# A change to a kernel

A Trainium2 kernel in Tile for eight cores. Each change is traced through the code before it is run; then its result is given, and at the end why.

## The inputs

From the reference program:

~~~python
D_MODEL = 1024
BATCH = 1
SEQ = 2048
DEPTH = 1
HEAD_DIM = 64
N_HEADS_A = 8
N_KV_A = 2
N_HEADS_B = 8
D_A = N_HEADS_A * HEAD_DIM
D_KV_A = N_KV_A * HEAD_DIM
D_B = N_HEADS_B * HEAD_DIM
D_MIX = D_A + D_B
D_IN = D_A + 2 * D_KV_A + 3 * D_B
D_FF = 4 * D_MODEL
D_PLE = 256
GRID_W = 64
ROPE_THETA = 10000.0
ROPE_HALF = HEAD_DIM // 2
Q_BLOCK = 128
DILATED_PATTERNS = ((128, 1), (512, 4), (2048, 16))
N_BUCKETS = 32
MAX_DISTANCE = 1024
EPS = 1e-6
NEG_BIG = -1e30
kernel_name = "hymba_axial_gqa_dilated_swa_encoder_layer"
_drawn_inputs = setup_float32
def setup_float32(seed: int = 0) -> dict:
    key = jax.random.key(0)
    ks = jax.random.split(key, 20)
    nrm = lambda k, shape, scale: jax.random.normal(k, shape, jnp.float32) * scale
    gain = lambda k, shape: 1.0 + 0.05 * jax.random.normal(k, shape, jnp.float32)
    return {
        "x": nrm(ks[0], (BATCH, SEQ, D_MODEL), 1.0),
        "p": nrm(ks[1], (DEPTH, BATCH, SEQ, D_PLE), 1.0),
        "w_in": nrm(ks[2], (DEPTH, D_MODEL, D_IN), D_MODEL ** -0.5),
        "g_attn_pre": gain(ks[3], (DEPTH, D_MODEL)),
        "g_q": gain(ks[4], (DEPTH, HEAD_DIM)),
        "g_k": gain(ks[5], (DEPTH, HEAD_DIM)),
        "g_out_a": gain(ks[6], (DEPTH, D_A)),
        "g_out_b": gain(ks[7], (DEPTH, D_B)),
        "w_out": nrm(ks[8], (DEPTH, D_MIX, D_MODEL), D_MIX ** -0.5),
        "g_attn_post": gain(ks[9], (DEPTH, D_MODEL)),
        "rel_bias": nrm(ks[10], (N_BUCKETS, N_HEADS_B), 0.5),
        "g_mlp_pre": gain(ks[11], (DEPTH, D_MODEL)),
        "w_ff1": nrm(ks[12], (DEPTH, D_MODEL, D_FF), D_MODEL ** -0.5),
        "w_ff2": nrm(ks[13], (DEPTH, D_FF, D_MODEL), D_FF ** -0.5),
        "g_mlp_post": gain(ks[14], (DEPTH, D_MODEL)),
        "g_ple": gain(ks[15], (DEPTH, D_MODEL)),
        "w_ple_gate": nrm(ks[16], (DEPTH, D_MODEL, D_MODEL), D_MODEL ** -0.5),
        "w_ple_proj": nrm(ks[17], (DEPTH, D_PLE, D_MODEL), D_PLE ** -0.5),
    }
def setup_float32(seed=0):
    import zlib
    import numpy as np
    out = dict(_drawn_inputs(seed))
    spreads = {}
    factors = {'g_ple': 23.875}
    for name, (base, spread) in spreads.items():
        noise = np.random.default_rng([zlib.crc32(name.encode()), seed]).standard_normal(out[name].shape)
        drawn = base * np.exp(spread * noise) if base else spread * noise
        out[name] = __import__('jax').numpy.asarray(drawn.astype(out[name].dtype))
    for name, factor in factors.items():
        out[name] = (out[name] * factor).astype(out[name].dtype)
    return out
def setup_inputs():
    return {k: jnp.asarray(v).astype(jnp.bfloat16) for k, v in setup_float32(0).items()}
~~~

## The kernel

This version passes the check below.

~~~python
import contextlib
import math
import ml_dtypes
import numpy as np
import concourse.bass as bass
from concourse import mybir
BF = mybir.dt.bfloat16
F32 = mybir.dt.float32
ACT = mybir.ActivationFunctionType
ALU = mybir.AluOpType
AX = mybir.AxisListType
GROUPS = [list(range(8))]
EPS = 1e-6
def input_shard_spec():
    own = ("core_a", "core_b", "hbm")
    return {"x": (None, own, None), "p": (None, None, own, None)}
def _bucket(rel):
    rel = np.asarray(rel)
    n = np.abs(rel)
    f = np.float32
    large = 8 + (
        np.log(np.maximum(n, 8).astype(f) / f(8)) / f(math.log(1024 / 8)) * f(8)
    ).astype(np.int32)
    large = np.minimum(large, 15)
    return np.where(rel > 0, 16, 0) + np.where(n < 8, n, large)
def _bias_select():
    sel = np.zeros((32, 1024), np.float32)
    def put(col, d, w):
        if w:
            sel[_bucket(d), col] = w
    for i in range(383):
        d = 191 - i
        if abs(d) <= 64:
            put(i, d, 1 + (d % 4 == 0) + (d % 16 == 0))
        if 16 < abs(d) <= 64:
            put(384 + i, 4 * d, 1 + (d % 4 == 0))
    for i in range(255):
        d = 127 - i
        if 16 < abs(d) <= 64:
            put(768 + i, 16 * d, 1)
    return sel
def _rope():
    t = np.arange(2048)
    inv = (10000.0 ** (-np.arange(16, dtype=np.float32) / 16)).astype(np.float32)
    ang = np.concatenate(
        [(t // 64)[:, None] * inv, (t % 64)[:, None] * inv], axis=-1
    ).astype(np.float32)
    tab = 8 * np.concatenate([np.cos(ang), np.sin(ang)], -1)
    tab = tab.reshape(16, 128, 64).transpose(1, 0, 2).reshape(128, 1024)
    return np.ascontiguousarray(tab).astype(ml_dtypes.bfloat16)
def kernel(tc, ins, outs):
    nc = tc.nc
    out = outs[0]
    x = ins["x"]
    dve, act, gps, pe, sp = nc.vector, nc.scalar, nc.gpsimd, nc.tensor, nc.sync
    c_ident = nc.inline_tensor(np.eye(128).astype(ml_dtypes.bfloat16), name="c_ident")
    c_sel = nc.inline_tensor(_bias_select().astype(ml_dtypes.bfloat16), name="c_sel")
    c_rope = nc.inline_tensor(_rope(), name="c_rope")
    act.preload_act_table_set("natural_log_exp_and_others")
    T2 = range(2)
    with contextlib.ExitStack() as es:
        es.enter_context(tc.manual_schedule())
        const = es.enter_context(tc.tile_pool(name="const", bufs=1))
        ps = es.enter_context(tc.psum_pool(name="ps", bufs=1))
        dram = es.enter_context(tc.tile_pool(name="dram", bufs=1, space=bass.MemoryType.DRAM))
        small = es.enter_context(tc.tile_pool(name="small", bufs=4))
        ffw = es.enter_context(tc.tile_pool(name="ffw", bufs=1))
        def bank(tag, shape, dtype=F32):
            return ps.tile(shape, dtype, tag=tag, name=tag, bufs=1)
        def unit(shape, dtype=F32):
            return ps.tile(shape, dtype, tag="u", name="u", bufs=2)
        def w16(name):
            return ffw.tile([128, 8, 1024], BF, tag="w16", name=name, bufs=5)
        es_att = contextlib.ExitStack()
        att = es_att.enter_context(tc.tile_pool(name="att", bufs=1, side="right"))
        es_proj = contextlib.ExitStack()
        early = es_proj.enter_context(tc.tile_pool(name="early", bufs=1))
        work = es_proj.enter_context(tc.tile_pool(name="work", bufs=2))
        w_in = ins["w_in"][0].rearrange("(k p) c -> p k c", p=128)
        xo = const.tile([128, 2, 1024], BF, name="xo")
        for t in T2:
            sp.dma_start(out=xo[:, t, :], in_=x[0, 128 * t : 128 * t + 128, :])
        w_kv = early.tile([128, 8, 256], BF, name="w_kv")
        sp.dma_start(out=w_kv[:], in_=w_in[:, :, 512:768])
        gcol = const.tile([128, 3, 8], BF, name="gcol")
        act.dma_start(out=gcol[:, 2], in_=ins["g_attn_pre"][0].rearrange("(k p) -> p k", p=128))
        ident = const.tile([128, 128], BF, name="ident")
        act.dma_start(out=ident[:], in_=c_ident[:, :])
        pid = sp.partition_id()
        kvh = pid // 4
        gqk = early.tile([128, 2, 64], BF, name="gqk")
        act.dma_start(out=gqk[:, 0], in_=ins["g_q"][0].partition_broadcast(128))
        act.dma_start(out=gqk[:, 1], in_=ins["g_k"][0].partition_broadcast(128))
        rown = early.tile([128, 2, 64], BF, name="rown")
        sp.dma_start(out=rown[:].rearrange("p t c -> p (t c)"), in_=c_rope[:, bass.ds(pid * 128, 128)])
        w_sb = early.tile([128, 8, 256], BF, name="w_sb")
        cols = [pid * 64, pid * 64 + 1792, pid * 64 + 768, pid * 64 + 1280]
        for j in T2:
            sp.dma_start(out=w_sb[:, :, j * 64 : j * 64 + 64], in_=w_in[:, :, bass.ds(cols[j], 64)])
        rope = early.tile([128, 16, 64], BF, name="rope")
        sp.dma_start(out=rope[:].rearrange("p t c -> p (t c)"), in_=c_rope[:, :])
        idle = early.tile([128, 512], BF, name="idle")
        dve.memset(idle[:], 0.0)
        def warm(n, cols):
            o = bank("b", [128, 512])
            for _ in range(n):
                pe.matmul(o[:, 0:cols], lhsT=idle[:, 0:128], rhs=idle[:, 0:cols], start=True, stop=True)
        warm(10, 512)
        eps1 = const.tile([128, 2], F32, name="eps1")
        dve.memset(eps1[:, 0:1], EPS)
        dve.memset(eps1[:, 1:2], 64 * EPS)
        mhalf = const.tile([128, 1], F32, name="mhalf")
        dve.memset(mhalf[:], -0.5)
        def rsqrt(dst, src, bias):
            act.activation(out=dst, in_=src, func=ACT.Ln, bias=bias)
            act.activation(out=dst, in_=dst, func=ACT.Exp, scale=-0.5)
        ka = att.tile([128, 2048], BF, name="ka")
        kbz = att.tile([128, 2048], BF, name="kbz")
        qkb = att.tile([128, 2048], BF, name="qkb")
        va = att.tile([128, 16, 66], BF, name="va")
        vb = att.tile([128, 16, 66], BF, name="vb")
        gps.memset(ka[64:128, :], 0.0)
        dve.memset(kbz[64:128, :], 0.0)
        dve.memset(vb[:, :, 64:66], 1.0)
        gpre = const.tile([128, 8], F32, name="gpre")
        dve.tensor_copy(out=gpre[:], in_=gcol[:, 2])
        def rope_tables(eng, t1, t2, src, which, n):
            g = gqk[:, which : which + 1, :]
            for h in T2:
                eng.tensor_mul(
                    out=t1[:, :, 32 * h : 32 * h + 32], in0=src[:, :, 0:32],
                    in1=g[:, :, 32 * h : 32 * h + 32].to_broadcast([128, n, 32]),
                )
            eng.tensor_mul(
                out=t2[:, :, 0:32], in0=src[:, :, 32:64], in1=gneg[:, which : which + 1, :].to_broadcast([128, n, 32])
            )
            eng.tensor_mul(out=t2[:, :, 32:64], in0=src[:, :, 32:64], in1=g[:, :, 0:32].to_broadcast([128, n, 32]))
        def norm_rope(v, t1, t2, shape, tag):
            sq = work.tile([128, *shape, 64], BF, name="sq" + tag)
            dve.tensor_mul(out=sq[:], in0=v, in1=v)
            s2 = small.tile([128, *shape], F32, name="s2" + tag)
            dve.tensor_reduce(out=s2[:], in_=sq[:], axis=AX.X, op=ALU.add)
            sf = s2[:].rearrange("p a b -> p (a b)") if len(shape) == 2 else s2[:]
            rsqrt(sf, sf, eps1[:, 1:2])
            a = work.tile([128, *shape, 64], BF, name="ra" + tag)
            b = work.tile([128, *shape, 64], BF, name="rb" + tag)
            e = (slice(None),) * (1 + len(shape))
            lo, hi = (*e, slice(0, 32)), (*e, slice(32, 64))
            dve.tensor_mul(out=a[:], in0=v, in1=t1)
            dve.tensor_mul(out=b[lo], in0=v[hi], in1=t2[lo])
            dve.tensor_mul(out=b[hi], in0=v[lo], in1=t2[hi])
            dve.tensor_add(out=a[:], in0=a[:], in1=b[:])
            dve.tensor_mul(out=v, in0=a[:], in1=s2[:].unsqueeze(len(shape) + 1).to_broadcast([128, *shape, 64]))
        xT_own = [[early.tile([128, 4, 128], BF, name=f"xT_own{t}{e}") for e in T2] for t in T2]
        xT_all = [[early.tile([128, 8, 4, 128], BF, name=f"xT_all{t}{e}") for e in T2] for t in T2]
        kv_own = early.tile([128, 520], BF, name="kv_own")
        kv_all = early.tile([128, 8, 520], BF, name="kv_all")
        dve.memset(kv_own[:, 256:520].rearrange("p (h t c) -> p t h c", h=2, t=2)[:, :, :, 64:66], 1.0)
        kv = bank("a", [128, 2, 256])
        cc = es_proj.enter_context(
            tc.collective(
                replica_groups=GROUPS, shared_outs=[*(e[:] for t in xT_all for e in t), kv_all[:]], sems=5
            )
        )
        def gather_x(t, e):
            dst = xT_all[t][e][:].rearrange("p r k c -> p r (k c)")
            sem = cc.sems[2 * t + e]
            inc = cc.remote_dma_broadcast_einops(
                dst, xT_own[t][e][:].rearrange("p k c -> p (k c)"), remote_sem=sem, repeat="R p f -> S p R f"
            )
            cc.wait_inc(sem, inc, acquire=[dst])
        xn, tps = [], []
        for t in T2:
            xn.append(work.tile([128, 1024], BF, name="xn"))
            ss = small.tile([128, 1], F32, name="ss")
            act.activation(out=xn[t][:], in_=xo[:, t, :], func=ACT.Square, scale=1 / 32, accum_out=ss[:])
            rsqrt(ss[:], ss[:], eps1[:, 0:1])
            dve.tensor_scalar_mul(xn[t][:], xo[:, t, :], ss[:])
        gneg = early.tile([128, 2, 32], BF, name="gneg")
        dve.tensor_scalar_mul(gneg[:], gqk[:, :, 32:64], -1.0)
        tk = early.tile([128, 2, 2, 64], BF, name="tk")
        rope_tables(dve, tk[:, 0], tk[:, 1], rown[:], 1, 2)
        t1q = early.tile([128, 16, 64], BF, name="t1q")
        t2q = early.tile([128, 16, 64], BF, name="t2q")
        for t in T2:
            tps.append([unit([128, 4, 128], BF) if t else bank("cd"[e], [128, 4, 128], BF) for e in T2])
            for k in range(8):
                pe.transpose(tps[t][k // 4][:, k % 4, :], xn[t][:, k * 128 : k * 128 + 128], ident[:])
            dve.tensor_tensor(
                out=xT_own[t][0][:], in0=tps[t][0][:], in1=gpre[:, 0:4].unsqueeze(2).to_broadcast([128, 4, 128]),
                op=ALU.mult,
            )
            for k in range(4):
                act.activation(
                    out=xT_own[t][1][:, k], in_=tps[t][1][:, k], func=ACT.Copy, scale=gpre[:, 4 + k : 5 + k]
                )
            if t == 0:
                gather_x(0, 0)
                gather_x(0, 1)
        for t in T2:
            for k in range(8):
                pe.matmul(
                    kv[:, t, :], lhsT=xT_own[t][k // 4][:, k % 4, :], rhs=w_kv[:, k, :], start=k == 0, stop=k == 7
                )
        passed = dram.tile([1, 2], BF, name="passed")
        sp.dma_start(out=passed[:], in_=xT_own[1][1][0:1, 0, 0:2])
        for j in (2, 3):
            sp.dma_start(out=w_sb[:, :, j * 64 : j * 64 + 64], in_=w_in[:, :, bass.ds(cols[j], 64)])
        rb = early.tile([32, 1], BF, name="rb")
        sp.dma_start(out=rb[:], in_=ins["rel_bias"][:, bass.ds(pid, 1)])
        sel = early.tile([32, 1024], BF, name="sel")
        sp.dma_start(out=sel[:], in_=c_sel[:, :])
        warm(8, 512)
        rope_tables(dve, t1q[:], t2q[:], rope[:], 0, 16)
        kvs = work.tile([128, 2, 2, 64], BF, name="kvs", bufs=1)
        dve.tensor_copy(
            out=kvs[:].rearrange("p h t c -> p t h c"), in_=kv[:, :, 0:128].rearrange("p t (h c) -> p t h c", h=2)
        )
        act.copy(
            out=kv_own[:, 256:520].rearrange("p (h t c) -> p t h c", h=2, t=2)[:, :, :, 0:64],
            in_=kv[:, :, 128:256].rearrange("p t (h c) -> p t h c", h=2),
        )
        norm_rope(
            kvs[:], tk[:, 0].unsqueeze(1).to_broadcast([128, 2, 2, 64]),
            tk[:, 1].unsqueeze(1).to_broadcast([128, 2, 2, 64]), [2, 2], "k",
        )
        tkk = bank("b", [128, 2, 128], BF)
        for hh in T2:
            pe.transpose(tkk[:, hh, :], kvs[:, hh].rearrange("p t c -> p (t c)"), ident[:])
        dve.tensor_copy(out=kv_own[:, 0:256].rearrange("p (t c) -> p t c", t=2), in_=tkk[:])
        inc = cc.remote_dma_broadcast_einops(kv_all[:], kv_own[:], remote_sem=cc.sems[4], repeat="R p f -> S p R f")
        cc.wait_inc(cc.sems[4], inc, acquire=[kv_all[:]])
        gather_x(1, 0)
        gather_x(1, 1)
        for t in T2:
            sp.dma_start(
                out=ka[0:64, :].rearrange("p (r t c) -> t p r c", r=8, t=2)[t],
                in_=kv_all[64 * t : 64 * t + 64, :, bass.ds(kvh * 128, 128)],
            )
        sp.dma_start(
            out=va[:].rearrange("p (r t) c -> p r (t c)", t=2), in_=kv_all[:, :, bass.ds(kvh * 132 + 256, 132)]
        )
        ys = [const.tile([128, 8, 128], BF, name=f"ys{t}") for t in T2]
        yr = [const.tile([128, 8, 128], BF, name=f"yr{t}") for t in T2]
        vdram = dram.tile([2048, 66], BF, name="vdram")
        vdv = vdram[:].rearrange("(r t p) c -> t p r c", t=2, p=128)
        def project(g, tags):
            t, r0 = g // 2, 4 * (g % 2)
            xt = xT_all[t]
            tiles = slice(2 * r0 + t, 2 * r0 + t + 7, 2)
            st = {}
            def natural(k):
                if k == 0:
                    st["pq"] = bank(tags[0], [128, 4, 128])
                for j in range(4):
                    pe.matmul(
                        st["pq"][:, j, :], lhsT=xt[k // 4][:, r0 + j, k % 4, :], rhs=w_sb[:, k, 0:128],
                        start=k == 0 and j == 0, stop=False, skip_group_check=True,
                    )
                if k == 7:
                    qd = st["qd"] = work.tile([128, 4, 128], BF, name="qd")
                    dve.tensor_copy(out=qd[:, :, 0:64], in_=st["pq"][:, :, 0:64])
                    act.copy(out=qd[:, :, 64:128], in_=st["pq"][:, :, 64:128])
                    gps.tensor_copy(out=vb[:, tiles, 0:64], in_=qd[:, :, 64:128])
                    sp.dma_start(out=vdv[t][:, r0 : r0 + 4, :], in_=vb[:, tiles, :])
                    norm_rope(qd[:, :, 0:64], t1q[:, tiles], t2q[:, tiles], [4], "q")
            def transposed_proj(k):
                if k == 0:
                    st["pb"] = bank("a", [128, 4, 128])
                pe.matmul(
                    st["pb"][:].rearrange("p r c -> p (r c)"), lhsT=w_sb[:, k, 128:256],
                    rhs=xt[k // 4][:, r0 : r0 + 4, k % 4, :], start=k == 0, stop=k == 7,
                )
                if k == 7:
                    cols = qkb[:].rearrange("p (r t c) -> t p r c", r=8, t=2)[t][:, r0 : r0 + 4, :]
                    dve.tensor_copy(out=cols, in_=st["pb"][:])
                    sp.dma_start(
                        out=kbz[0:64, :].rearrange("p (r t c) -> t p r c", r=8, t=2)[t][:, r0 : r0 + 4, :],
                        in_=cols[64:128],
                    )
            def queries():
                tq = bank(tags[1], [128, 4, 128], BF)
                for j in range(4):
                    pe.transpose(tq[:, j, :], st["qd"][:, j, :], ident[:])
                qas[g] = att.tile([128, 4, 128], BF, name="qa", bufs=4)
                dve.tensor_copy(out=qas[g][:], in_=tq[:])
            return (
                [lambda k=k: natural(k) for k in range(8)], [lambda k=k: transposed_proj(k) for k in range(8)], [queries]
            )
        LAG = 2
        pipe = []
        def step(scores, weights, *fill):
            scores()
            pipe.append(weights)
            if len(pipe) > LAG:
                pipe.pop(0)()
            for f in fill:
                f()
        def drain(*fill):
            pipe.pop(0)()
            for f in fill:
                f()
        def mixer_a(g):
            t, r0 = g // 2, 4 * (g % 2)
            st = {}
            def scores(kp):
                s = unit([128, 2, 512])
                for e in T2:
                    j = 2 * kp + e
                    pe.matmul(
                        s[:, e, :], lhsT=ka[:, 128 * j : 128 * j + 128],
                        rhs=qas[g][:].rearrange("p a c -> p (a c)"), start=True, stop=True,
                    )
                st[kp] = att.tile([128, 2, 512], BF, name="pt", bufs=3)
                act.activation(out=st[kp][:], in_=s[:], func=ACT.Exp, scale=0.125)
            def weights(kp):
                if kp == 0:
                    st["o"] = bank("cd"[g % 2], [128, 4, 66])
                oa = st["o"]
                for e in T2:
                    j = 2 * kp + e
                    for i in range(4):
                        pe.matmul(
                            oa[:, i, 0:65], lhsT=st[kp][:, e, 128 * i : 128 * i + 128], rhs=va[:, j, 0:65],
                            start=j == 0 and i == 0, stop=False, skip_group_check=True,
                        )
                if kp == 7:
                    rd = small.tile([128, 4], F32, name="rda")
                    dve.reciprocal(out=rd[:], in_=oa[:, :, 64])
                    dve.tensor_mul(
                        out=ys[t][:, r0 : r0 + 4, 0:64], in0=oa[:, :, 0:64],
                        in1=rd[:].unsqueeze(2).to_broadcast([128, 4, 64]),
                    )
            return [((lambda k=k: scores(k)), (lambda k=k: weights(k))) for k in range(8)]
        qas = [None] * 4
        p0, p1, p2, p3 = project(0, "bc"), project(1, "dc"), project(2, "bd"), project(3, "bb")
        for f in p0[0] + p0[1] + p1[0] + p0[2] + p1[1] + p1[2]:
            f()
        eb = early.tile([32, 1], BF, name="eb")
        act.activation(out=eb[:], in_=rb[:], func=ACT.Exp)
        mrow = early.tile([128, 1024], BF, name="mrow")
        for hh in T2:
            mp = bank("cd"[hh], [128, 512])
            pe.matmul(
                mp[:], lhsT=eb[:].to_broadcast([32, 128]), rhs=sel[:, hh * 512 : hh * 512 + 512],
                start=True, stop=True,
            )
            dve.tensor_copy(out=mrow[:, hh * 512 : hh * 512 + 512], in_=mp[:])
        mdram = dram.tile([128, 1024], BF, name="mdram")
        sp.dma_start(out=mdram[:], in_=mrow[:])
        m1 = att.tile([128, 4, 256], BF, name="m1")
        m2 = att.tile([128, 4, 256], BF, name="m2")
        m3 = att.tile([128, 128], BF, name="m3")
        md = mdram[:]
        sp.dma_start(out=m1[:], in_=bass.AP(md.tensor, md.offset + 127, [[1023, 128], [0, 4], [1, 256]]))
        sp.dma_start(out=m2[:], in_=bass.AP(md.tensor, md.offset + 384 + 127, [[1023, 128], [0, 4], [1, 256]]))
        sp.dma_start(out=m3[:], in_=bass.AP(md.tensor, md.offset + 768 + 127, [[1023, 128], [1, 128]]))
        w_out = w16("w_out")
        wo = ins["w_out"][0]
        sp.dma_start(out=w_out[0:64], in_=wo[0:512, :].rearrange("(h p) d -> p h d", p=64))
        sp.dma_start(out=w_out[64:128], in_=wo[512:1024, :].rearrange("(h p) d -> p h d", p=64))
        f1 = ins["w_ff1"][0].rearrange("(k p) f -> p k f", p=128)
        w_ff1 = []
        def load_ff1(c):
            w_ff1.append(w16("w_ff1"))
            for e in T2:
                sp.dma_start(
                    out=w_ff1[c][:, 4 * e : 4 * e + 4, :], in_=f1[:, 4 * e : 4 * e + 4, c * 1024 : c * 1024 + 1024]
                )
        load_ff1(0)
        fill = p2[0] + p2[1] + p2[2] + p3[0] + p3[1] + p3[2]
        a0, a1 = mixer_a(0), mixer_a(1)
        for n, u in enumerate(a0 + a1[:4]):
            step(*u, *fill[3 * n : 3 * n + 3])
        es_proj.close()
        es_b = contextlib.ExitStack()
        attb = es_b.enter_context(tc.tile_pool(name="attb", bufs=1, side="right"))
        v2 = attb.tile([128, 4, 4, 66], BF, name="v2")
        v3 = attb.tile([128, 16, 66], BF, name="v3")
        vv = vdram[:].rearrange("(j p r) c -> r p j c", p=128, r=4)
        for rr in range(4):
            sp.dma_start(out=v2[:, rr], in_=vv[rr])
        sp.dma_start(out=v3[:], in_=vdram[:].rearrange("(p r) c -> p r c", r=16))
        go = const.tile([128, 8], BF, name="go")
        sp.dma_start(out=go[0:64], in_=ins["g_out_a"][0].rearrange("(h p) -> p h", p=64))
        sp.dma_start(out=go[64:128], in_=ins["g_out_b"][0].rearrange("(h p) -> p h", p=64))
        sp.dma_start(out=gcol[:, 0], in_=ins["g_mlp_pre"][0].rearrange("(k p) -> p k", p=128))
        sp.dma_start(out=gcol[:, 1], in_=ins["g_ple"][0].rearrange("(k p) -> p k", p=128))
        grow = const.tile([128, 2, 1024], BF, name="grow")
        sp.dma_start(out=grow[:, 0], in_=ins["g_attn_post"][0].partition_broadcast(128))
        sp.dma_start(out=grow[:, 1], in_=ins["g_mlp_post"][0].partition_broadcast(128))
        for c in (1, 2):
            load_ff1(c)
        for u in a1[4:]:
            step(*u)
        ob = []
        started = [False] * 4
        def pv(v, pt, lo, n, step):
            if not ob:
                ob.extend(bank(t, [65, 512]) for t in "abcd")
            c0 = 0
            while c0 < n:
                t0 = lo + c0 * step
                b = t0 // 512
                m = min(n - c0, -(-((b + 1) * 512 - t0) // step))
                o = t0 - 512 * b
                pe.matmul(
                    ob[b][:, o : o + (m - 1) * step + 1 : step], lhsT=v, rhs=pt[:, c0 : c0 + m],
                    start=not started[b], stop=False, skip_group_check=True,
                )
                started[b] = True
                c0 += m
        def band(k_of, q_of, v_of, n_of, m, step_):
            lim = [n_of(j) for j in range(4)]
            st = {}
            def scores():
                s = unit([128, 4, 256])
                pt = st["pt"] = att.tile([128, 4, 256], BF, name="pt", bufs=3)
                for j, (a0, a1) in enumerate(lim):
                    q0 = q_of(j) + step_ * a0
                    pe.matmul(
                        s[:, j, a0:a1], lhsT=kbz[:, k_of(j) : k_of(j) + 127 * step_ + 1 : step_],
                        rhs=qkb[:, q0 : q0 + step_ * (a1 - a0 - 1) + 1 : step_], start=True, stop=True,
                    )
                f = slice(lim[0][0], 768 + lim[3][1])
                sf, pf, mf = (z[:].rearrange("p a b -> p (a b)") for z in (s, pt, m))
                act.activation(out=pf[:, f], in_=sf[:, f], func=ACT.Exp, scale=0.125)
                dve.tensor_mul(out=pf[:, f], in0=pf[:, f], in1=mf[:, f])
            def weights():
                for j, (a0, a1) in enumerate(lim):
                    pv(v_of(j), st["pt"][:, j, a0:a1], q_of(j) + step_ * a0, a1 - a0, step_)
            return scores, weights
        def comb(u):
            st = {}
            def scores():
                s = unit([128, 8, 128])
                pt = st["pt"] = att.tile([128, 8, 128], BF, name="pt", bufs=3)
                for jj in range(8):
                    rr = 8 * u + jj
                    pe.matmul(
                        s[:, jj, :], lhsT=kbz[:, rr : rr + 2033 : 16], rhs=qkb[:, rr : rr + 2033 : 16],
                        start=True, stop=True,
                    )
                act.activation(out=pt[:], in_=s[:], func=ACT.Exp, scale=0.125)
                dve.tensor_mul(out=pt[:], in0=pt[:], in1=m3[:].unsqueeze(1).to_broadcast([128, 8, 128]))
            def weights():
                for jj in range(8):
                    rr = 8 * u + jj
                    pv(v3[:, rr, 0:65], st["pt"][:, jj, :], rr, 128, 16)
            return scores, weights
        units_b = [
            band(
                lambda j, u=u: 512 * u + 128 * j, lambda j, u=u: 512 * u + 128 * j - 64,
                lambda j, u=u: vb[:, 4 * u + j, 0:65],
                lambda j, u=u: (64 if 4 * u + j == 0 else 0, 192 if 4 * u + j == 15 else 256), m1, 1,
            )
            for u in range(4)
        ]
        units_b += [
            band(
                lambda j, r=r: r + 512 * j, lambda j, r=r: r + 512 * j - 256, lambda j, r=r: v2[:, r, j, 0:65],
                lambda j: (64 if j == 0 else 0, 192 if j == 3 else 256), m2, 4,
            )
            for r in range(4)
        ]
        units_b += [comb(u) for u in T2]
        for u in units_b:
            step(*u)
        obs = attb.tile([65, 2048], BF, name="obs")
        def finish_b1():
            for b in (2, 0, 1, 3):
                dve.tensor_copy(out=obs[:, 512 * b : 512 * b + 512], in_=ob[b][:])
        def finish_b2(hh):
            tb = bank("ab"[hh], [128, 4, 2, 66], BF)
            for i in range(8):
                c0 = 1024 * hh + 128 * i
                pe.transpose(tb[:, i // 2, i % 2, 0:65], obs[:, c0 : c0 + 128], ident[0:65, 0:65])
            rd = small.tile([128, 4, 2], F32, name="rd")
            dve.reciprocal(out=rd[:], in_=tb[:, :, :, 64])
            for t in T2:
                dve.tensor_mul(
                    out=ys[t][:, 4 * hh : 4 * hh + 4, 64:128], in0=tb[:, :, t, 0:64],
                    in1=rd[:, :, t : t + 1].to_broadcast([128, 4, 64]),
                )
        late = es.enter_context(tc.tile_pool(name="late", bufs=1, reuse_waits="tile"))
        work = es.enter_context(tc.tile_pool(name="work2", bufs=2, reuse_waits="tile"))
        def mean_sq(src, n, dst, on_dve=False):
            junk = work.tile([128, 1024], BF, name="junk", bufs=1)
            j = junk[:, 0 : int(np.prod(src.shape[1:]))]
            if len(src.shape) == 3:
                j = j.rearrange("p (a b) -> p a b", a=src.shape[1])
            if on_dve:
                dve.scalar_tensor_tensor(j, src, 1 / n, src, ALU.mult, ALU.mult, accum_out=dst)
            else:
                act.activation(out=j, in_=src, func=ACT.Square, scale=n**-0.5, accum_out=dst)
        def transposed(src, tag):
            tp = bank(tag, [128, 8, 128], BF)
            for k in range(8):
                pe.transpose(tp[:, k, :], src[:, 128 * k : 128 * k + 128], ident[:])
            return tp
        def times_rows(dst, src, g):
            dve.tensor_tensor(out=dst, in0=src, in1=g.unsqueeze(2).to_broadcast([128, 8, 128]), op=ALU.mult)
        def mm512(o, lhsT, w, n, c):
            for k in range(n):
                pe.matmul(
                    o[:], lhsT=lhsT(k), rhs=w(k)[:, 512 * c : 512 * c + 512], start=k == 0, stop=k == n - 1
                )
        def residual_stats(st, o, c, g):
            if c == 0:
                st["v"] = small.tile([128, 2], F32, name="v")
                st["og"] = work.tile([128, 1024], F32, name="og")
            mean_sq(o[:], 1024, st["v"][:, c : c + 1])
            dve.tensor_mul(
                out=st["og"][:, 512 * c : 512 * c + 512], in0=o[:], in1=grow[:, g, 512 * c : 512 * c + 512]
            )
        def residual_sum(st, g, bias, res, dst):
            v = st["v"]
            if g == 0:
                dve.tensor_add(out=v[:, 0:1], in0=v[:, 0:1], in1=v[:, 1:2])
                rsqrt(v[:, 0:1], v[:, 0:1], bias)
            else:
                dve.scalar_tensor_tensor(v[:, 0:1], v[:, 0:1], bias, v[:, 1:2], ALU.add, ALU.add)
                gps.tensor_tensor(out=v[:, 0:1], in0=v[:, 0:1], in1=mhalf[:], op=ALU.pow)
            for c in T2:
                cs = slice(512 * c, 512 * c + 512)
                dve.scalar_tensor_tensor(dst[:, cs], st["og"][:, cs], v[:, 0:1], res[:, cs], ALU.mult, ALU.add)
        h1 = [late.tile([128, 1024], BF, name=f"h1{t}") for t in T2]
        h2 = [late.tile([128, 1024], BF, name=f"h2{t}") for t in T2]
        x2 = [late.tile([128, 8, 128], BF, name=f"x2{t}") for t in T2]
        x3 = [late.tile([128, 8, 128], BF, name=f"x3{t}") for t in T2]
        fT = [late.tile([128, 32, 128], BF, name=f"fT{t}") for t in T2]
        e1 = [late.tile([128, 1], F32, name=f"e1{t}") for t in T2]
        ppj = late.tile([128, 2, 1024], BF, name="ppj")
        def post_attention(t, tags):
            st = {}
            def norms():
                v = small.tile([128, 2], F32, name="vy")
                for a in T2:
                    mean_sq(yr[t][:, :, 64 * a : 64 * a + 64], 512, v[:, a : a + 1], t == 0)
                rsqrt(v[:], v[:], eps1[:, 0:1])
                st["yn"] = work.tile([128, 8, 128], BF, name="yn")
                for a in T2:
                    dve.tensor_scalar_mul(
                        st["yn"][:, :, 64 * a : 64 * a + 64], yr[t][:, :, 64 * a : 64 * a + 64], v[:, a : a + 1]
                    )
            def turn():
                tp = transposed(st["yn"][:].rearrange("p a b -> p (a b)"), tags[0])
                st["yT"] = work.tile([128, 8, 128], BF, name="yT")
                times_rows(st["yT"][:], tp[:], go[:])
            def out_proj(c):
                st[c] = bank(tags[1 - c], [128, 512])
                mm512(st[c], lambda k: st["yT"][:, k, :], lambda k: w_out[:, k, :], 8, c)
                residual_stats(st, st[c], c, 0)
            def add():
                residual_sum(st, 0, eps1[:, 0:1], xo[:, t, :], h1[t])
            def turn2():
                tp = transposed(h1[t], tags[0])
                times_rows(x2[t][:], tp[:], gcol[:, 0, :])
                mean_sq(h1[t][:], 1024, e1[t][:], True)
                dve.tensor_scalar_add(e1[t][:], e1[t][:], EPS)
                dve.tensor_mul(out=e1[t][:], in0=e1[t][:], in1=e1[t][:])
                dve.tensor_scalar_mul(e1[t][:], e1[t][:], EPS)
            return norms, turn, lambda: out_proj(0), lambda: out_proj(1), add, turn2
        def ff1(t, tags):
            def piece(f):
                pf = bank(tags[(f // 4) % len(tags)], [128, 4, 128])
                for e in range(4):
                    c0 = 128 * ((f + e) % 8)
                    for k in range(8):
                        pe.matmul(
                            pf[:, e, :], lhsT=w_ff1[f // 8][:, k, c0 : c0 + 128], rhs=x2[t][:, k, :],
                            start=k == 0, stop=k == 7,
                        )
                rl = work.tile([128, 4, 128], BF, name="rl")
                act.activation(out=rl[:], in_=pf[:], func=ACT.Relu)
                dve.tensor_mul(out=fT[t][:, f : f + 4, :], in0=rl[:], in1=rl[:])
            return [lambda f=f: piece(f) for f in range(0, 32, 4)]
        def p_projection(tags):
            poT = const.tile([128, 2, 2, 128], BF, name="poT")
            tpp = bank(tags[0], [128, 2, 2, 128], BF)
            for t in T2:
                for k in T2:
                    pe.transpose(tpp[:, t, k, :], po[:, t, 128 * k : 128 * k + 128], ident[:])
            dve.tensor_copy(out=poT[:], in_=tpp[:])
            for t in T2:
                for c in T2:
                    pq = bank(tags[c], [128, 512])
                    mm512(pq, lambda k: poT[:, t, k, :], lambda k: w_ple[:, k, :], 2, c)
                    act.activation(out=ppj[:, t, 512 * c : 512 * c + 512], in_=pq[:], func=ACT.Copy, scale=0.5)
        def ff2(o, t, c, ks):
            for k in ks:
                pe.matmul(
                    o[:], lhsT=fT[t][:, k, :], rhs=w_ff2[k // 8][:, k % 8, 512 * c : 512 * c + 512],
                    start=k == 0, stop=k == 31,
                )
        es_cc = contextlib.ExitStack()
        cc = es_cc.enter_context(tc.collective(replica_groups=GROUPS, shared_outs=[y[:] for y in yr], sems=2))
        passed2 = dram.tile([1, 2], BF, name="passed2")
        w_ple = late.tile([128, 2, 1024], BF, name="w_ple")
        po = const.tile([128, 2, 256], BF, name="po")
        def swap(t):
            inc = cc.remote_dma_broadcast_einops(
                yr[t][:], ys[t][:], remote_sem=cc.sems[t], rearrange="R p S f -> S p R f"
            )
            cc.wait_inc(cc.sems[t], inc, acquire=[yr[t][:]])
            if t == 0:
                sp.dma_start(out=passed2[:], in_=yr[0][0:1, 0, 0:2])
                sp.dma_start(out=w_ple[:], in_=ins["w_ple_proj"][0].rearrange("(k p) d -> p k d", p=128))
                sp.dma_start(out=po[:], in_=ins["p"][0, 0].rearrange("(t p) d -> p t d", p=128))
                load_ff1(3)
        post0, post1 = post_attention(0, "ab"), post_attention(1, "cd")
        fills = {
            1: [finish_b1],
            4: [lambda: finish_b2(0), lambda: finish_b2(1), lambda: swap(0)],
            9: [post0[0]], 11: [post0[1]], 13: [post0[2]], 14: [post0[3]], 15: [post0[4]],
        }
        for n, u in enumerate(mixer_a(2) + mixer_a(3)):
            step(*u, *fills.get(n, []))
        drain()
        drain()
        swap(1)
        es_cc.close()
        es_b.close()
        es_att.close()
        arrived = dram.tile([1, 2], BF, name="arrived")
        sp.dma_start(out=arrived[:], in_=yr[1][0:1, 0, 0:2])
        late2 = es.enter_context(tc.tile_pool(name="late2", bufs=1, side="right", reuse_waits="tile"))
        f2 = ins["w_ff2"][0].rearrange("(k p) d -> p k d", p=128)
        w_ff2 = []
        for c in range(4):
            w_ff2.append(late2.tile([128, 8, 1024], BF, name=f"w_ff2{c}") if c < 2 else w16("w_ff2"))
            for e in T2:
                sp.dma_start(
                    out=w_ff2[c][:, 4 * e : 4 * e + 4, :], in_=f2[:, 8 * c + 4 * e : 8 * c + 4 * e + 4, :]
                )
        w_gate = w16("w_gate")
        sp.dma_start(out=w_gate[:], in_=ins["w_ple_gate"][0].rearrange("(k p) d -> p k d", p=128))
        p_projection("cd")
        post0[5]()
        f10 = ff1(0, "ab")
        for n in range(8):
            f10[n]()
            for k in {1: [0], 2: [1], 3: [2, 3], 4: [4], 6: [5]}.get(n, []):
                post1[k]()
        for n, f in enumerate(ff1(1, "cdab")):
            f()
        every = [w16("every") for _ in T2]
        cc = es.enter_context(
            tc.collective(replica_groups=GROUPS, shared_outs=[e[:] for e in every], sems=6)
        )
        gple = const.tile([128, 8], F32, name="gple")
        dve.tensor_copy(out=gple[:], in_=gcol[:, 1])
        fin = h1
        def tail(t, tags, n):
            st = {}
            def turn(e):
                tp = unit([128, 4, 128], BF)
                for k in range(4):
                    pe.transpose(tp[:, k, :], h2[t][:, 512 * e + 128 * k : 512 * e + 128 * k + 128], ident[:])
                (act.copy if e and t else dve.tensor_copy)(out=x3[t][:, 4 * e : 4 * e + 4], in_=tp[:])
            def scale():
                v = st["v"] = small.tile([128, 2], F32, name="v3")
                for e in T2:
                    mean_sq(h2[t][:, 512 * e : 512 * e + 512], 256, v[:, e : e + 1])
                dve.scalar_tensor_tensor(v[:, 0:1], v[:, 0:1], 4 * EPS, v[:, 1:2], ALU.add, ALU.add)
                gps.tensor_tensor(out=v[:, 0:1], in0=v[:, 0:1], in1=mhalf[:], op=ALU.pow)
            w = 1024 // n
            def gate(c):
                cs = slice(w * c, w * c + w)
                o = bank(tags[c % len(tags)], [128, w])
                for k in range(8):
                    pe.matmul(o[:], lhsT=x3[t][:, k, :], rhs=w_gate[:, k, cs], start=k == 0, stop=k == 7)
                th = work.tile([128, w], BF, name="th")
                act.activation(out=th[:], in_=o[:], func=ACT.Tanh, scale=st["v"][:, 0:1])
                gp = work.tile([128, w], F32, name="gp")
                dve.scalar_tensor_tensor(gp[:], th[:], 1.0, ppj[:, t, cs], ALU.add, ALU.mult)
                dve.tensor_add(out=fin[t][:, cs], in0=gp[:], in1=h2[t][:, cs])
                sem = cc.sems[c if t == 0 else 2 + c]
                inc = cc.remote_dma_broadcast_einops(
                    every[t][:, :, cs], fin[t][:, cs], remote_sem=sem, repeat="R p f -> S p R f"
                )
                cc.wait_inc(sem, inc, acquire=[every[t][:, :, cs]])
                sp.dma_start(
                    out=out[0].rearrange("(r t p) d -> t p r d", r=8, t=2)[t][:, :, cs], in_=every[t][:, :, cs]
                )
            return turn, scale, gate
        for k in range(8):
            dve.tensor_scalar_mul(w_gate[:, k, :], w_gate[:, k, :], gple[:, k : k + 1])
        st0, st1 = {}, {}
        for c in T2:
            o = bank("ab"[c], [128, 512])
            ff2(o, 0, c, range(32))
            residual_stats(st0, o, c, 1)
        residual_sum(st0, 1, e1[0][:], h1[0], h2[0])
        turn, scale, gate = tail(0, "ab", 2)
        o = bank("c", [128, 512])
        ff2(o, 1, 0, range(0, 14))
        turn(0)
        turn(1)
        scale()
        ff2(o, 1, 0, range(14, 22))
        gate(0)
        ff2(o, 1, 0, range(22, 32))
        residual_stats(st1, o, 0, 1)
        gate(1)
        o = bank("d", [128, 512])
        ff2(o, 1, 1, range(32))
        residual_stats(st1, o, 1, 1)
        residual_sum(st1, 1, e1[1][:], h1[1], h2[1])
        turn, scale, gate = tail(1, "abcd", 4)
        turn(0)
        turn(1)
        scale()
        for c in range(4):
            gate(c)
~~~

## The check

Each version is built for the chip and then run in the instruction-level simulator with its race detector on. The run must end, and the outputs must be finite and agree with the reference within bounds. A version can fail by a data race, a semaphore race, a deadlock, NaN or inf, wrong values, a read of memory that it has not written, or a refusal by the build. The simulator fills memory that was never written with NaN and refuses most reads of bytes that still belong to an earlier tile. Tile gives a tile its slot at its first write; tiles of one tag take their slots in the order in which the code first writes them, while other ready work may be reordered; a deadlock over slots is found when the kernel is built.

## Change 1, to the kernel above

~~~diff
--- before.py
+++ after.py
@@ -4,6 +4,8 @@
 import numpy as np
 import concourse.bass as bass
 from concourse import mybir
+from concourse.libnrt import PhysicalAddress
+from concourse.replica_groups import get_dma_mask_from_physical, logical_to_physical_core_id
 BF = mybir.dt.bfloat16
 F32 = mybir.dt.float32
 ACT = mybir.ActivationFunctionType
@@ -651,6 +653,7 @@
         gple = const.tile([128, 8], F32, name="gple")
         dve.tensor_copy(out=gple[:], in_=gcol[:, 1])
         fin = h1
+        rows = out[0].rearrange("(r t p) d -> t p r d", r=8, t=2)
         def tail(t, tags, n):
             st = {}
             def turn(e):
@@ -675,14 +678,14 @@
                 gp = work.tile([128, w], F32, name="gp")
                 dve.scalar_tensor_tensor(gp[:], th[:], 1.0, ppj[:, t, cs], ALU.add, ALU.mult)
                 dve.tensor_add(out=fin[t][:, cs], in0=gp[:], in1=h2[t][:, cs])
-                sem = cc.sems[c if t == 0 else 2 + c]
+                if t:
+                    return
+                sem = cc.sems[c]
                 inc = cc.remote_dma_broadcast_einops(
                     every[t][:, :, cs], fin[t][:, cs], remote_sem=sem, repeat="R p f -> S p R f"
                 )
                 cc.wait_inc(sem, inc, acquire=[every[t][:, :, cs]])
-                sp.dma_start(
-                    out=out[0].rearrange("(r t p) d -> t p r d", r=8, t=2)[t][:, :, cs], in_=every[t][:, :, cs]
-                )
+                sp.dma_start(out=rows[t][:, :, cs], in_=every[t][:, :, cs])
             return turn, scale, gate
         for k in range(8):
             dve.tensor_scalar_mul(w_gate[:, k, :], w_gate[:, k, :], gple[:, k : k + 1])
@@ -707,9 +710,32 @@
         ff2(o, 1, 1, range(32))
         residual_stats(st1, o, 1, 1)
         residual_sum(st1, 1, e1[1][:], h1[1], h2[1])
+        warm_up = unit([128, 512])
+        for _ in range(10):
+            pe.matmul(warm_up[:], lhsT=ident[:], rhs=x3[0][:, 0:4, :], start=True, stop=True)
         turn, scale, gate = tail(1, "abcd", 4)
+        scale()
         turn(0)
         turn(1)
-        scale()
         for c in range(4):
             gate(c)
+        for arm in tc.SwitchCoreId([mybir.EngineType.Pool]):
+            rank = arm.logical % 8
+            phys = [logical_to_physical_core_id(arm.logical - rank + r, arm.node_id_4) for r in range(8)]
+            to = PhysicalAddress.from_phys(phys[0], node_id=arm.node_id_4)
+            masks = [get_dma_mask_from_physical(p, phys[0]) for p in phys]
+            for c in range(4):
+                cs = slice(256 * c, 256 * c + 256)
+                if rank:
+                    cc.remote_dma(
+                        every[1][:, rank, cs], fin[1][:, cs], remote_sem=cc.sems[2 + c], pid=to.pnc,
+                        routing_id=to.rid, dma_engine_mask=masks[rank],
+                    )
+                else:
+                    cc.wait_inc(
+                        cc.sems[2 + c], sum(m.bit_count() for m in masks[1:]), acquire=[every[1][:, 1:8, cs]]
+                    )
+        for c in range(4):
+            cs = slice(256 * c, 256 * c + 256)
+            sp.dma_start(out=rows[1][:, 0, cs], in_=fin[1][:, cs])
+            sp.dma_start(out=rows[1][:, 1:8, cs], in_=every[1][:, 1:8, cs])
~~~

### Trace

1. The diff, hunk by hunk.
 - Imports: `PhysicalAddress`, `get_dma_mask_from_physical`, `logical_to_physical_core_id`.
 - `rows`: a view of `out[0]` with axes t, p, r, d.
 - `gate`: for t = 1 it returns after writing `fin[1][:, cs]`. The t = 0 half keeps its broadcast on `cc.sems[0]`, `cc.sems[1]`, with the store through `rows`.
 - Before the second tail: `warm_up = unit([128, 512])`, tag "u", and ten matmuls; `scale()` moves ahead of `turn(0)` and `turn(1)`.
 - After the gates: a Pool `SwitchCoreId`. Ranks 1 to 7 send `fin[1]` into `every[1][:, rank, cs]` of rank 0 on `cc.sems[2 + c]`; rank 0 waits.
 - Four pairs of SP stores into `rows[1]`: row 0 from `fin[1]`, rows 1 to 7 from `every[1]`.

2. `rows`. The old expression was `out[0].rearrange(...)[t][:, :, cs]`, and the new one is the same view bound to a name. For t = 0 the store covers r = 0..7 and 512 columns for each of c = 0, 1. `rows[1][:, 0, cs]` is [128, 256] and matches `fin[1][:, cs]`; `rows[1][:, 1:8, cs]` is [128, 7, 256] and matches `every[1][:, 1:8, cs]`. Shapes close.

3. `warm_up`. Tag "u" has two slots sized by the largest tile, [128, 2, 512] F32, 4 KiB per partition, two banks. Tags a, b, c, d take four more, eight in all. The new tile is 2 KiB, so no bank is added.
 Is the operand legal? `lhsT=ident[:]` is [128, 128] bf16. `rhs=x3[0][:, 0:4, :]` is 4 × 128 = 512 moving columns, within the 512 limit of the Trainium skill's TensorE page, and the output fills exactly one bank.
 `x3[0]` was filled by `turn(0)` and `turn(1)` of the first tail. Each matmul has `start=True`, so nothing accumulates. Nobody reads the result.
 Do slots rotate safely? Order of "u" tiles: first tail's two `tp`, `warm_up`, second tail's two `tp`. The `warm_up` slot's old reader is the copy into `x3[0]`, which the matmuls also depend on. The last `tp` waits on PE work in that slot only, and PE is in program order. No cycle.

4. `scale()` first. It reads `h2[1]` through `mean_sq(h2[t][:, 512 * e : ...])` and writes `st["v"]`, then Pool raises it to -0.5. `residual_sum(st1, ...)` wrote `h2[1]` just before. No PSUM tile is involved, and "v3" has four slots. `gate` reads `st["v"]` afterwards. The move changes only the order on ACT and VectorE.

5. `gate(c)` for t = 1: w = 256, c = 0..3, cs = 0:256, 256:512, 512:768, 768:1024. Banks a, b, c, d, one each. `fin = h1`, and `h1[1]` was last read by `residual_sum` before `h2[1]` was complete, so the write to `fin[1]` follows it. All four pieces are written before any send that names them. Closed.

6. Semaphores. t = 0 uses indices 0, 1; t = 1 uses 2, 3, 4, 5; `sems=6` covers them. On rank 0 each of indices 2..5 has one wait:
 `cc.sems[2 + c], sum(m.bit_count() for m in masks[1:])`.
 Senders r = 1..7 use `dma_engine_mask=masks[rank]`, with `masks[r]` computed by the same call on the same pair. If each masked engine posts one, the total is that sum. The Trainium skill says a DMA's participating engines each post a strongly ordered +1; how a masked remote send counts is not printed, but the wait counts the very mask sent. All seven senders must finish for the sum to be met, so no subset can satisfy it.
 Does the wait block anything that the senders need? Rank 0's Pool waits after all of its own gates and both t = 0 broadcasts, and the senders wait on nothing from rank 0 except readiness given by the collective. No cycle.

7. The branch is on Pool only. `arm.logical % 8` gives the rank and `phys[0]` the core behind rank 0. `every[1][:, rank, cs]` is [128, 256], equal to `fin[1][:, cs]`. Destinations for r = 1..7 are disjoint, and rank 0 acquires exactly `every[1][:, 1:8, cs]`. On rank 0 the stores therefore read own data for row 0 and received data for rows 1..7. Rank 0 is right.

8. The stores stand outside the switch, so every core runs
 `sp.dma_start(out=rows[1][:, 1:8, cs], in_=every[1][:, 1:8, cs])`.
 Who writes those bytes on core 3? Its arm is `if rank:`, whose `cc.remote_dma` is addressed with `pid=to.pnc`, rank 0. No core addresses core 3: every sender uses `phys[0]`. The old code broadcast to every core and each waited. With that removed, core 3's local `every[1]` receives nothing.
 What lies there? Tag "w16" has five slots. Order: `w_out`, `w_ff1` 0..3, `w_ff2` 2 and 3, `w_gate`, `every` 0 and 1. That makes ten tiles, so `every[1]` takes a slot that held an earlier weight tile. Only the collective's `shared_outs` claim and the arms name it; no local data write happens on ranks 1..7.
 So seven cores read bytes still holding weights. The simulator refuses most reads of bytes that belong to an earlier tile, unless the `shared_outs` claim changes their ownership, which is not printed.

9. Does the row-0 store matter elsewhere? On core 3, `rows[1][:, 0, cs]` gets core 3's own `fin[1]`, which belongs at r = 3. So `out` on ranks 1..7 is wrong in row 0 of t = 1 and stale in rows 1..7. If only rank 0's output is compared, these values do no harm; the printed lines do not say which core's output is taken. The shape of the code suggests an intent that only rank 0 counts.

10. Race on the sends: is `fin[1]` rewritten after them? It is not; the SP row-0 stores only read it. On rank 0 the reads of `every[1]` follow Pool's acquiring wait. No race is visible.

11. Weighing. The matmul filler, the `scale()` move, the semaphore sums and rank 0's data path all close. The open place is step 8: on ranks 1..7 the store of `every[1][:, 1:8, cs]` reads bytes that nothing on those cores receives, in a recycled "w16" slot. That read happens on every schedule and precedes any comparison of outputs. Wrong values on those cores rank second. A pass would need the claim in `shared_outs` to count as ownership and only rank 0's output to be compared. The forecast is a refused read of another tile's bytes, with considerable doubt.

Verdict before the run: it reads memory that it has not written, or goes out of bounds (chance of passing: 45 in 100).

### Result

The version read memory that it had not written, or went out of bounds.

~~~text
concourse.bass_interp.WorkerFailure: Worker process crashed during simulation: 3 (exit code 1), 4 (exit code 1), 5 (exit code 1), 7 (exit code 1)
Worker 3 raised RuntimeError: Attempt to read data for sbuf tensor every_2105 (id: 197) accessed memory that's potentially conflicting with
- w_ff1_1179 (line 75, id: 140)
(The other workers' errors are in this exception's `raised`, and on stderr.)
~~~

## Trying a fix

Step 8 of the trace found this fault. Worker 3's `every_2105` is its `every[1]`, still covering bytes of `w_ff1_1179`: ranks 1 to 7 receive nothing, yet run the store outside the switch. A repair can confine the gathered stores, with the misplaced row 0 store, to rank 0's arm.

~~~diff
--- before.py
+++ after.py
@@ -736,6 +736,4 @@
                         cc.sems[2 + c], sum(m.bit_count() for m in masks[1:]), acquire=[every[1][:, 1:8, cs]]
                     )
-        for c in range(4):
-            cs = slice(256 * c, 256 * c + 256)
-            sp.dma_start(out=rows[1][:, 0, cs], in_=fin[1][:, cs])
-            sp.dma_start(out=rows[1][:, 1:8, cs], in_=every[1][:, 1:8, cs])
+                    gps.dma_start(out=rows[1][:, 0, cs], in_=fin[1][:, cs])
+                    gps.dma_start(out=rows[1][:, 1:8, cs], in_=every[1][:, 1:8, cs])
~~~

Only rank 0, which acquires `every[1][:, 1:8, cs]`, then reads it; its stores wait for that arm's count. Pool issues them because the switch branches Pool alone, and no send follows them on rank 0. Ranks 1 to 7 leave their second half of `out` unwritten, which fails if their output is compared. The count of the masked sends is also untested, since the refused read came first. Passing is somewhat likelier than not. Chance of passing: 66 in 100.

The patched version passed the check.

The pass confirms that the store on ranks 1 to 7 was the fault, and the patch cures it: those ranks no longer read `every[1]`. What the try calls their second half of `out` is its t = 1 rows, every other block of 128 rows; on those ranks it now stays unwritten, and the check accepts that. It gives up issue from SP for rank 0's eight stores, which now sit in Pool's queue. The row 0 hunk was not tested alone, and the patched version was not run on a chip.

## Why change 1 failed

The rule comes from the task's check: most reads of bytes that still belong to an earlier tile are refused. Before the change each core's `every[1]` was filled by the broadcasts of all eight cores, and `cc.wait_inc(sem, inc, acquire=...)` made each core's store wait for them. On a chip the stale read would only copy old weights into rows whose values are not compared; rank 0's data path is unaffected.

The trace in hindsight. The forecast named the right kind of failure, and step 8 decided it. Step 6 is false in "Does the wait block anything": `cc.wait_inc`, as called here, only declares a count and holds no engine, so "Rank 0's Pool waits after all of its own gates" is not what happens; rank 0's later reads of `every[1]` wait instead. Step 10's "Pool's acquiring wait" is false likewise. Step 6's increment total rested on a guess about masks; the patched version passes with it, which supports it in the simulator. The result settles step 8's doubt: `shared_outs` alone did not make the bytes `every[1]`'s. The pass of the patched version, in which ranks 1 to 7 do not store the t = 1 rows of `out` at all, settles step 9's: those rows on other ranks are not held against it.

To carry over. When a broadcast becomes a send to one core, check each later read of the destination that still runs on all cores, and who writes that recycled tile on the cores that no longer receive.
